# A change to a kernel

A Trainium2 kernel in raw Bass. Each change is traced through the code before it is run; then its result is given, and at the end why.

## The inputs

From the reference program:

~~~python
D_MODEL = 1024
BATCH = 1
SEQ = 2048
DEPTH = 1
DEC_BATCH = 8
DEC_SEQ = 1
PAST_LEN = 16384
PAGE_SIZE = 128
MIX_W = D_MODEL
H_A = D_MODEL // 256
DK = 128
DV = 128
W_A = H_A * DV
QKV_DIM = 2 * H_A * DK + H_A * DV
CONV_W = 4
DN_CHUNK = 64
W_B = MIX_W - W_A
H_B = 4
DH_B = W_B // H_B
GM_CHUNK = 128
D_FF = 4 * D_MODEL
OFF_G = QKV_DIM
OFF_A = OFF_G + W_A
OFF_B = OFF_A + H_A
OFF_U = OFF_B + H_A
OFF_V = OFF_U + W_B
PROJ_DIM = OFF_V + W_B
EPS = 1e-6
kernel_name = "hymba_gdn_gmlp_decode_step"
_drawn_inputs = setup_inputs
def setup_inputs(seed: int = 0) -> dict:
    key = jax.random.key(seed)
    ks = jax.random.split(key, 20)
    f32 = jnp.float32
    def nrm(k, shape, scale):
        return jax.random.normal(k, shape, f32) * scale
    dt = jnp.exp(jax.random.uniform(ks[8], (DEPTH, H_A), f32, math.log(1e-3), math.log(1e-1)))
    return {
        'x_prompt': nrm(ks[0], (BATCH, SEQ, D_MODEL), 1.0),
        'x_sample': nrm(ks[1], (DEC_BATCH, DEC_SEQ, D_MODEL), 1.0),
        'state_delta': nrm(ks[2], (DEPTH, DEC_BATCH, H_A, DK, DV), 0.05),
        'state_conv': nrm(ks[3], (DEPTH, DEC_BATCH, CONV_W - 1, QKV_DIM), 1.0),
        'norm_mix_g': 1.0 + nrm(ks[4], (DEPTH, D_MODEL), 0.05),
        'w_in': nrm(ks[5], (DEPTH, D_MODEL, PROJ_DIM), D_MODEL ** -0.5),
        'conv_w': nrm(ks[6], (DEPTH, CONV_W, QKV_DIM), CONV_W ** -0.5),
        'A_log': jnp.log(jax.random.uniform(ks[7], (DEPTH, H_A), f32, 1.0, 16.0)),
        'dt_bias': dt + jnp.log(-jnp.expm1(-dt)),
        'o_norm_g': 1.0 + nrm(ks[9], (DEPTH, DV), 0.05),
        'v_norm_g': 1.0 + nrm(ks[10], (DEPTH, W_B), 0.05),
        'w_s': nrm(ks[11], (DEPTH, H_B, GM_CHUNK, GM_CHUNK), GM_CHUNK ** -0.5),
        'b_s': 1.0 + nrm(ks[12], (DEPTH, H_B, GM_CHUNK), 0.1),
        'w_o': nrm(ks[13], (DEPTH, MIX_W, D_MODEL), MIX_W ** -0.5),
        'norm_ffn_g': 1.0 + nrm(ks[14], (DEPTH, D_MODEL), 0.05),
        'w_up': nrm(ks[15], (DEPTH, D_MODEL, D_FF), D_MODEL ** -0.5),
        'w_down': nrm(ks[16], (DEPTH, D_FF, D_MODEL), D_FF ** -0.5),
        'norm_f_g': 1.0 + nrm(ks[17], (D_MODEL,), 0.05),
    }
def setup_inputs(seed=0):
    import zlib
    import numpy as np
    out = dict(_drawn_inputs(seed))
    spreads = {}
    factors = {'o_norm_g': 3.177}
    for name, (base, spread) in spreads.items():
        noise = np.random.default_rng([zlib.crc32(name.encode()), seed]).standard_normal(out[name].shape)
        drawn = base * np.exp(spread * noise) if base else spread * noise
        out[name] = __import__('jax').numpy.asarray(drawn.astype(out[name].dtype))
    for name, factor in factors.items():
        out[name] = (out[name] * factor).astype(out[name].dtype)
    return out
~~~

## The kernel

This version passes the check below. Parts that the changes do not touch are left out, as marked.

~~~python
import itertools
from contextlib import ExitStack
import concourse.bass as bass
from concourse import mybir
F32 = mybir.dt.float32
F32R = mybir.dt.float32r
I32 = mybir.dt.int32
ALU = mybir.AluOpType
ACT = mybir.ActivationFunctionType
AX = mybir.AxisListType
P = 128
D = 1024
KT = D // P
T = 2048
NCH = T // P
NS = 8
TW = T + NS
H = 4
DK = 128
HW = H * DK
QKV = 3 * HW
OFF_A = QKV + HW
# ... lines 23 to 28 left out
def head(ap, h, w=P):
    return ap[:, h * w:(h + 1) * w]
def heads(ap, n=H):
    return ap.rearrange("p (h d) -> p h d", h=n)
# ... lines 33 to 36 left out
def wait(eng, sem, value):
    if isinstance(value, int) and value <= 0:
        return
    eng.wait_ge(sem, value)
# ... lines 41 to 49 left out
def rsqrt(eng, sem, base, r, m, tmp, fused=False):
# ... lines 51 to 68 left out
    rsqrt(dve, sem, base, r, m, tmp, fused=True)
# ... lines 70 to 74 left out
        last = pe.matmul(out, wh, xh, start=False, stop=stop and k == n - 1, skip_group_check=skip)
    return last
class Stats:
    def __init__(self, c, st, tag, junk, cols=NBT):
        self.c, self.junk = c, junk
        self.ss, self.ms, self.rt, self.rs = (st.sb(tag + n, [P, cols]) for n in ("ss", "ms", "rt", "rs"))
        self.squared, self.ms_made, self.refined = c.sem(tag + "squared"), c.sem(tag + "ms_made"), c.sem(tag + "refined")
    def square(self, act, m, col, src, r=P):
        wait(act, self.squared, m)
        act.activation(self.junk[0:r, :], src, ACT.Square, accum_out=self.ss[0:r, col:col + 1]).then_inc(self.squared, 1)
    def scales(self, eng, pair, col, n=2, r=P):
        eng.wait_ge(self.squared, pair * 2 + n)
        cols = slice(col, col + n)
# ... lines 88 to 90 left out
    def scaled(self, eng, pair, col, out, src, gain, r=P):
        eng.wait_ge(self.refined, (pair + 1) * RSQRT_STEPS)
        return eng.scalar_tensor_tensor(out=out, in0=src, scalar=self.rs[0:r, col:col + 1], in1=gain[0:r, :],
                                        op0=ALU.mult, op1=ALU.mult)
class Shared:
    pass
class Stage:
    def __init__(self, nc, stack):
        self.nc, self.stack = nc, stack
    def sb(self, name, shape, dt=F32):
        return self.stack.enter_context(self.nc.sbuf_tensor(name, shape, dt))
# ... lines 102 to 148 left out
HALF = P // 2
# ... lines 150 to 171 left out
    out, done, j = {t: [] for t in tiles}, 0, 1
# ... lines 173 to 259 left out
        self.c, self.io, self.bank, self.ga_exp = c, io, bank, ga_exp
# ... lines 261 to 290 left out
        rows = (slice(0, EARLY_ROWS), slice(EARLY_ROWS, HALF))[part]
# ... lines 292 to 311 left out
        c, s, nm, bank = self.c, self.s, self.nm[n % 2], self.bank[n % 2]
# ... lines 313 to 318 left out
        dve.tensor_scalar(self.ms[:], self.ss[:], EPS, None, ALU.add).then_inc(s["ms_made"], 1)
# ... lines 320 to 341 left out
        rows, cols = HALF - 1 - j, j
# ... lines 343 to 351 left out
    nc, sem, psum = c.nc, c.sem, c.psum
    st = Stage(nc, stack)
    sb = st.sb
    h_hi = sb("h_hi", [P, KT, TW], F32R)
    h_lo = sb("h_lo", [P, KT, TW], F32R)
    w_raw = c.up_room[:].rearrange("p (a k q) -> p a k q", a=2, k=KT)
    w_hi = [sb(f"w_hi{i}", [P, KT, P], F32R) for i in range(2)]
    w_lo = [sb(f"w_lo{i}", [P, KT, P], F32R) for i in range(2)]
# ... lines 360 to 365 left out
    xn = room[:, 0:2 * D].rearrange("p (a d) -> p a d", a=2)
# ... lines 367 to 369 left out
    c.both = sb("ab_both", [AB, 2 * H])
# ... lines 371 to 379 left out
    squared, ms_made, refined, xn_made = sem("n_squared"), sem("n_ms_made"), sem("n_refined"), sem("n_xn_made")
    turned, hi_made, lo_made = sem("n_turned"), sem("n_hi_made"), sem("n_lo_made")
# ... lines 382 to 645 left out
            def turn(i):
                r = rows_of(i)
                eng.wait_ge(xn_made, i + 1)
                for half in range(2):
                    n = 2 * i + half
                    wait(eng, lo_made, n - 2)
                    for q in range(4):
                        last = eng.transpose(n_banks[n % 3][:, q * r:(q + 1) * r],
                                             xn[0:r, i % 2, (4 * half + q) * P:(4 * half + q + 1) * P], c.ident[0:r, 0:r])
                    last.then_inc(turned, 1)
# ... lines 656 to 705 left out
    nc, sem, psum = c.nc, c.sem, c.psum
    loaded, masked, turned, copied = sem("ws_loaded"), sem("ws_masked"), sem("ws_turned"), sem("ws_copied")
# ... lines 708 to 715 left out
        eng.affine_select(out=ws, in_=ws, compare_op=ALU.is_ge, fill=0.0, base=0,
                          pattern=[[0, H], [-1, P]], channel_multiplier=1).then_inc(masked, 1)
# ... lines 718 to 726 left out
NHB = H * NS
UNITS_S = NHB // 4
class SampleRows:
# ... lines 730 to 737 left out
        self.rsqrt = sem("s_rsqrt")
# ... lines 739 to 750 left out
        self.bank, self.turned = c.psum[6], c.psum[7]
# ... lines 752 to 756 left out
        for half in range(2):
# ... lines 758 to 815 left out
        c, cols = self.c, slice(half * 512, (half + 1) * 512)
# ... lines 817 to 860 left out
        c, s, own, bank = self.c, self.s, self.own, self.bank
# ... lines 862 to 868 left out
        cols = slice(0, 2 * NHB + NS)
        dve_rsqrt(dve, self.rsqrt, 0, self.rs[:, cols], self.ms[:, cols], self.rt[:, cols])
    def dve_rows(self, dve):
        s, bank = self.s, self.bank
# ... lines 873 to 898 left out
        dve.tensor_tensor(self.sq[:, 0:NHB], self.o[:], self.o[:], ALU.mult).then_inc(s["o_squared"], 1)
# ... lines 900 to 905 left out
        cols = slice(0, NHB)
# ... lines 907 to 917 left out
        cols = slice(half * 512, (half + 1) * 512)
# ... lines 919 to 923 left out
    def dve_update(self, dve, u, bank):
        dve.wait_ge(self.s["outer_ready"], u + 1)
        for i in range(4):
            n = 4 * u + i
            ins = dve.scalar_tensor_tensor(out=self.state(n), in0=self.state(n), scalar=self.eg[:, n:n + 1], in1=head(bank, i),
# ... lines 929 to 934 stand in the diff
    nc, sem, psum = c.nc, c.sem, c.psum
# ... lines 936 to 943 left out
    def two(name, shape=(P, HW), dt=F32):
# ... lines 945 to 966 left out
    S, ga = c.S, c.ga
    rows = SampleRows(c, io, st)
    rows.dmask = [t[0:NHB, :] for t in (gb, braw, vt, c.v_gain, U, w, av, vbn)]
    first_rows = c.xn_room[:].rearrange("p (a d) -> p a d", d=D)
    first_up = c.up_room[:].rearrange("p (a k q) -> p a k q", a=2, k=KT)
# ... lines 972 to 974 left out
    names = """kt_loaded qt_loaded0 qt_loaded1 v_loaded gate_loaded vb_loaded ut_loaded gb_loaded t64_loaded0 t64_loaded1 n21_loaded0 n21_loaded1 xres_loaded0 xres_loaded1
# ... lines 976 to 982 stand in the diff
    s = {n: sem("m_" + n) for n in names}
    pv = io["p_dram"].rearrange("(f p) t -> p f t", p=P)
    tv = io["t_dram"].rearrange("(b h c) (i j) -> b c i h j", b=2, h=H, j=HALF)
    rows_of = lambda n: slice(n * P, (n + 1) * P)
# ... lines 987 to 990 left out
    def turn(pe, bank, src):
        for h in range(H):
            last = pe.transpose(head(bank, h), head(src, h), c.ident[:])
        return last
    def by_head(pe, bank, lhsT, rhs, opens=True, closes=True, group=False):
        for h in range(H):
            last = pe.matmul(head(bank, h), head(lhsT, h), head(rhs, h), start=(h == 0 if group else True) and opens,
                             stop=(h == H - 1 if group else True) and closes, skip_group_check=group)
        return last
    def pe_out(pe, o, half, part):
        hi, lo, bank, cols = oT_hi[o % 2], oT_lo[o % 2], (bG, bH)[half], slice(half * 512, (half + 1) * 512)
# ... lines 1002 to 1012 left out
        last = three_pass(pe, bank, [(hi[:, k, :], lo[:, k, :], c.wo_hi[:, k, cols], c.wo_lo[:, k, cols])
# ... lines 1014 to 1016 left out
    def pe_pass(pe, n):
# ... lines 1018 to 1059 left out
        if F:
# ... lines 1061 to 1072 left out
            for h in range(H):
                last = pe.matmul(head(bY[0:HALF, :], h, HALF), head(N21[f % 2][HALF:P, :], h, HALF), head(U, h)[HALF:P, HALF:P],
# ... lines 1075 to 1078 left out
        if F:
# ... lines 1080 to 1082 left out
            for h in range(H):
                last = pe.matmul(head(bY[0:HALF, :], h, HALF), head(T64[f % 2][0:HALF, :], h, HALF), head(xs[:, :], h, HALF),
# ... lines 1085 to 1087 left out
        cols = slice(half * 512, (half + 1) * 512)
# ... lines 1089 to 1092 left out
        dve.tensor_tensor(x1[o % 2][:, cols], (bG, bH)[half], xres[o % 2][:, cols], ALU.add).then_inc(s["x1_made"], 1)
# ... lines 1094 to 1123 left out
            dve.tensor_tensor(ob[:], bF, c.b_row[:], ALU.add).then_inc(s["ob_sum"], 1)
# ... lines 1125 to 1150 left out
            dve.tensor_scalar(ms[:, H:H + 1], ss8[:], 1.0 / HW, EPS, ALU.mult, ALU.add).then_inc(s["ms_made"], 1)
# ... lines 1152 to 1156 left out
            dve.tensor_tensor(heads(oa[:]), heads(bO), along(rs[:, 0:H]), ALU.mult).then_inc(s["oa_part"], 1)
# ... lines 1158 to 1163 left out
            dve.tensor_tensor(heads(av[:]), heads(vt[:]), along(c.alpha[:, f, :]), ALU.mult).then_inc(s["av_made"], 1)
            dve.wait_ge(s["q_squared"], f + 1)
            dve.tensor_scalar(epsq[f % 2][:], ssq[:], EPS, DK * EPS, ALU.add, ALU.mult).then_inc(s["epsq_made"], 1)
# ... lines 1167 to 1173 left out
            dve.tensor_copy(heads(U[0:HALF, :])[:, :, HALF:P], heads(bY[0:HALF, 0:H * HALF])).then_inc(s["u_final"], 1)
# ... lines 1175 to 1295 left out
    def load_w_o(sp, k):
        wait(sp, wo_lo_made, k - WO_ROOMS + 1)
        at = WO_ORDER[k] * P
# ... lines 1299 to 1350 left out
    with nc.Block() as block:
# ... lines 1352 to 1374 left out
        def _(pe):
            rows.pe_sums(pe)
            for n in range(PASSES):
# ... lines 1378 to 1390 left out
                if n == NCH:
# ... lines 1392 to 1394 left out
                    pe.wait_ge(s["ob_sum"], NCH)
# ... lines 1396 to 1398 left out
            for u in (6, 7):
                pe.wait_ge(rows.s["updated"], u - 3)
                rows.pe_outer(pe, u, outer_banks[u])
# ... lines 1402 to 1407 stand in the diff
            dve.memset(U[:], 0.0).then_inc(s["zeroed"], 1)
# ... lines 1409 to 1433 left out
        def _(act):
# ... lines 1435 to 1437 left out
            for n in range(PASSES + 1):
# ... lines 1439 to 1441 left out
                if n == 1:
                    for k in range(KT):
                        cut_w_o_hi(act, k)
                    rows.act_delta(act)
                if n == 2:
# ... lines 1447 to 1452 stand in the diff
            for n in range(PASSES):
# ... lines 1454 to 1456 left out
                if n == NCH - 1:
                    for u, names in enumerate((("dif_made", "eg_made"), ("pt_b",), ("av_made",), ("vbn_made",))):
# ... lines 1459 to 1471 left out
TH = 344
NBL = 3
PAIRS = FF // (2 * P)
STEPS = NBL * PAIRS
K7 = 7
A_KS, B_KS = (0, 2, 4, 6), (1, 3, 5)
RAW_KS = (0, 1, 6)
# ... lines 1479 to 1490 stand in the diff
SQUARED = {x: n for n, x in enumerate([x for x in SEQ if x[1] in (1, 4, 5, 6)])}
ROWS0 = 6
# ... lines 1493 to 1518 left out
def ffn(c, io, stack):
    nc, sem, psum = c.nc, c.sem, c.psum
# ... lines 1521 to 1526 left out
    ns_ss, ns_ms, ns_rt, ns_rs = (sb("ns_" + x, [P, 1]) for x in ("ss", "ms", "rt", "rs"))
    with ExitStack() as up_stack:
        us = Stage(nc, up_stack)
        ub = lambda name, shape, dt=F32: us.sb("f_" + name, shape, dt)
        hraw = ub("h_raw", [P, KT, 2 * TH])
        tbuf = ub("t_buf", [P, 4 * 2 * TH])
        hc = ub("h_cut", [P, K7, 2, 4, TH], F32R)
# ... lines 1534 to 1553 left out
    xn = c.xn_room[:].rearrange("p (a d) -> p a d", d=D)
# ... lines 1555 to 1557 left out
    h_sum = [by_k(c.xn_room[:, 0:T4]), by_k(c.xn_room[:, T4:2 * T4]), by_k(tbuf[:, 0:T4]), by_k(tbuf[:, T4:2 * T4])]
    stage = [tbuf[:, i * D:(i + 1) * D].rearrange("p (k q) -> p k q", k=KT) for i in range(2)]
    z_flat = z[:].rearrange("p a b t -> p (a b t)")
    early_rows = [z_flat[:, i * D:(i + 1) * D] for i in range(2)]
    z_in = [xn[:, i, :].rearrange("p (q t) -> p q t", q=2) for i in range(4)] + [gain.rearrange("p (q t) -> p q t", q=2), spare[:]]
    z_s1 = c.up_room[:, 0:D].rearrange("p (q t) -> p q t", q=2)
    dn_t1 = c.up_room[:, D:2 * D].rearrange("p (q t) -> p q t", q=2)
    s_acc = c.x_s_room
# ... lines 1566 to 1572 stand in the diff
        f_squared fms_made f_refined fms_made_d f_refined_d fin_made y_stored""".split()
    s = {nm: sem("f_" + nm) for nm in names}
    up_loaded = [s["up_loaded0"], s["up_loaded1"]]
    row_loaded = [s[f"row_loaded{i}"] for i in range(4)]
    staged = [s["staged0"], s["staged1"]]
# ... lines 1578 to 1601 left out
    def h_quarter(half, t):
        return hraw[:, 4 * half:4 * half + 4, t * TH:(t + 1) * TH]
    def h_source(k):
        return {0: h_quarter(0, 0), 1: h_quarter(1, 0), 2: h_sum[1], 3: h_sum[0], 4: h_sum[2], 5: h_quarter(1, 1), 6: h_sum[3]}[k]
    def z_of(u, k):
        a, t = {1: (0, 0), 4: (1, 1), 5: (0, 1), 6: (1, 0)}[k]
        return z[:, u % 2, a, t * TH:(t + 1) * TH]
# ... lines 1609 to 1615 stand in the diff
        return z_in[Z_SLOTS[m][q]]
# ... lines 1617 to 1626 left out
    with nc.Block() as block:
        @block.sync
        def _(eng):
            def load_up(u):
                p = u % PAIRS
                eng.dma_start(up_raw[u % 2][:, 0], w_up[:, :, 2 * p * P:(2 * p + 1) * P]).then_inc(up_loaded[u % 2], 16)
                eng.dma_start(up_raw[u % 2][:, 1, 0:4], w_up[:, 0:4, (2 * p + 1) * P:(2 * p + 2) * P]).then_inc(up_loaded[u % 2], 16)
            def load_a22(u):
                p = u % PAIRS
                eng.dma_start(a22[u % 3], w_up[:, 4:8, (2 * p + 1) * P:(2 * p + 2) * P]).then_inc(a22_loaded[u % 3], 16)
            def load_row(i):
# ... lines 1638 to 1651 stand in the diff
                else:
                    cols, w = LATER[i] * P - HT0, P
                eng.dma_start(hT[:, :, cols:cols + w], stage[i % 2][:, :, 0:w], allow_slow_non_contiguous=True).then_inc(staged[i % 2], 16)
            def load_h(b):
# ... lines 1656 to 1662 stand in the diff
            def store_z(u, a):
                b, p = u // PAIRS, u % PAIRS
                cols = slice(b * 2 * TH, (b + 1) * 2 * TH)
                eng.wait_ge(s["squared"], SQUARED[(u, 5 + a)] + 1)
                eng.dma_start(zT[2 * p + a, :, cols], z[:, u % 2, a, :]).then_inc(z_stored[u % 2][a], 16)
            def load_z(m, q):
                g, ch, slot = m // 2, m % 2, Z_SLOTS[m][q]
                t, a = q // 2, q % 2
                last = (1 + ch) * PAIRS + 2 * g
                for u in (last, last + 1):
# ... lines 1673 to 1679 stand in the diff
                            eng.wait_ge(z_stored[i][j], 8 * STEPS)
# ... lines 1681 to 1685 left out
                cols = slice(ch * D + t * 512, ch * D + (t + 1) * 512)
                eng.dma_start(z_in[slot], zT4[g, a, :, :, cols]).then_inc(z_loaded[slot], 16)
            def load_dn(g, q):
                if g:
                    eng.wait_ge(s["dn_lo"], K7 * (g - 1) + {0: 2, 1: 4, 2: 6, 3: 5}[q] + 1)
# ... lines 1691 to 1697 stand in the diff
                last = 2 * PAIRS + 2 * g
                for u in (last, last + 1):
# ... lines 1700 to 1712 left out
            for i in range(2):
                eng.dma_start(early_rows[i], io["x1_dram"][(4 + i) * P:(5 + i) * P, :]).then_inc(s["early_loaded"], 16)
# ... lines 1715 to 1722 stand in the diff
                if k == 5 and u + 3 < STEPS:
                    eng.wait_ge(s["w_lo"], AT[(u, 6)] + 1)
# ... lines 1725 to 1775 left out
        def _(pool):
            def sum_up(u):
# ... lines 1778 to 1782 left out
                pool.tensor_tensor(tile(0), quarter(u, 1, 0), quarter(u, 1, 1), ALU.add).then_inc(s["w_sum"], 1)
                if u:
                    pool.wait_ge(s["w_lo"], AT[(u - 1, 2)] + 1)
                pool.wait_ge(s["w_sum"], 4 * u + 1)
                pool.tensor_tensor(tile(1), tile(0), quarter(u, 0, 0), ALU.subtract).then_inc(s["w_sum"], 1)
                if u:
                    pool.wait_ge(s["w_lo"], AT[(u - 1, 4)] + 1)
                pool.tensor_tensor(tile(2), quarter(u, 0, 0), quarter(u, 1, 0), ALU.subtract).then_inc(s["w_sum"], 1)
                if u:
# ... lines 1792 to 1807 stand in the diff
                            (h_quarter(1, 0), h_sum[1]))[i]
                pool.tensor_tensor(h_sum[i][:, half], one[:, half], two[:, half], ALU.subtract).then_inc(s["h_sum_p"], 1)
# ... lines 1810 to 1847 left out
            def sum_dn_second(g):
                pool.wait_ge(s["dn_lo"], K7 * g + 1)
                pool.wait_ge(s["dn_sum"], 4 * g + 2)
                pool.tensor_tensor(b11, b22, dn_t1, ALU.subtract).then_inc(s["dn_sum"], 1)
            def sum_dn_last(g):
                pool.wait_ge(s["dn_lo"], K7 * g + 2)
# ... lines 1854 to 1862 stand in the diff
            pool.wait_ge(s["ns_made"], 1)
            rsqrt(pool, s["ns_refined"], 0, ns_rs[0:n, :], ns_ms[0:n, :], ns_rt[0:n, :])
            pool.tensor_scalar(row_ms[:], c.x1_ss[:, NBT:], 1.0 / D, EPS, ALU.mult, ALU.add).then_inc(s["row_ms_made"], 1)
            pool.wait_ge(s["row_ms_made"], 1)
            rsqrt(pool, s["row_refined"], 0, c.x1_rs[:, NBT:], row_ms[:], row_rt[:])
            for u in range(2, STEPS):
# ... lines 1869 to 1897 left out
        def _(act):
            def w_cut_hi(at):
                u, k = SEQ[at]
                if k == 6:
                    act.wait_ge(a22_loaded[u % 3], 16 * (u // 3 + 1))
                elif k in RAW_KS:
                    act.wait_ge(up_loaded[u % 2], 32 * (u // 2 + 1))
                else:
                    act.wait_ge(s["w_sum"], 4 * u + {3: 1, 2: 2, 4: 3, 5: 4}[k])
# ... lines 1907 to 1936 stand in the diff
                act.activation(stage[i % 2][:, 0:4, 0:r], heads(turn_bank(ROWS0 + i, 0)[:, 0:4 * r]), ACT.Copy).then_inc(s["ht_a"], 1)
            def copy_part(u, k):
                act.wait_ge(s["done"], AT[(u, k)] + 1)
                if u:
                    act.wait_ge(s["squared"], SQUARED[(u - 1, {0: 1, 2: 5, 3: 4}[k])] + 1)
                act.activation(part_of(k), bank_b(u) if k == 3 else bank_a(u), ACT.Copy).then_inc(s["copied"], 1)
            def square_z(u, k):
# ... lines 1944 to 1950 left out
                act.wait_ge(s["relued"], SQUARED[(u, k)] + 1)
                act.activation(z_of(u, k), part_of(k), ACT.Square).then_inc(s["squared"], 1)
            def z_cut_hi(m, k):
                tick = K7 * m + k
                if tick >= 3:
                    act.wait_ge(s["y_ready"], 2 * (tick - 3) + 2)
# ... lines 1957 to 1963 stand in the diff
                else:
                    act.wait_ge(s["z_sum"], 4 * m + {3: 1, 4: 2, 2: 3, 5: 4}[k])
                act.activation(ring[tick % 3][:, 0], z_source(m, k), ACT.Copy).then_inc(s["z_hi"], 1)
            def dn_cut_hi(g, k):
# ... lines 1968 to 1974 stand in the diff
                    act.wait_ge(s["done"], len(SEQ))
                    if k >= 3:
                        for i, j in itertools.product(range(2), range(2)):
                            act.wait_ge(z_stored[i][j], 8 * STEPS)
# ... lines 1979 to 1983 left out
            def zs_cut_hi(g):
                act.wait_ge(s["zs_sum"], 2 * g + 2)
                wait(act, s["s_ready"], 2 * (g - 1))
                act.activation(zs[:, g % 2, :, 0:n], zs_raw[:, g % 2], ACT.Copy).then_inc(s["zs_hi"], 1)
            def square_row(row, col, src):
                r = src.shape[0]
# ... lines 1990 to 2008 stand in the diff
                    square_z(*SEQ[tick - 1])
# ... lines 2010 to 2013 left out
                if u % PAIRS == PAIRS - 1 and u + 1 < STEPS:
# ... lines 2015 to 2050 left out
        def _(dve):
            def w_cut_lo(at):
                u, k = SEQ[at]
# ... lines 2054 to 2068 stand in the diff
                if i == 0:
                    dve.wait_ge(s["early_loaded"], 32)
                dve.scalar_tensor_tensor(out=early_rows[i], in0=early_rows[i], scalar=c.x1_rs[:, 4 + i:5 + i], in1=gain,
                                         op0=ALU.mult, op1=ALU.mult).then_inc(s["rows_scaled"], 1)
            def scale_later(i):
# ... lines 2074 to 2080 stand in the diff
                if LATER[i] == NBT:
                    dve.wait_ge(s["row_refined"], RSQRT_STEPS)
                dve.wait_ge(row_loaded[i % 4], 16 * (i // 4 + 1))
                dve.scalar_tensor_tensor(out=out, in0=out, scalar=c.x1_rs[:, LATER[i]:LATER[i] + 1], in1=gain,
                                         op0=ALU.mult, op1=ALU.mult).then_inc(s["rows_scaled"], 1)
# ... lines 2086 to 2088 left out
                dve.tensor_tensor(part_of(k), bank_a(u) if k == 4 else bank_b(u), part_of(k), ALU.add).then_inc(s["summed"], 1)
# ... lines 2090 to 2119 left out
            def root(i, row, after):
                cols = slice(row, after)
                dve.wait_ge(s["f_squared"], after + 1)
                dve.tensor_scalar(fms[:, cols], fss[:, cols], 1.0 / D, EPS, ALU.mult, ALU.add).then_inc(s["fms_made_d"], 1)
                dve.wait_ge(s["fms_made_d"], i + 1)
# ... lines 2125 to 2149 stand in the diff
                    sum_part(u, k)
# ... lines 2151 to 2154 left out
                if u % PAIRS == PAIRS - 1 and u + 1 < STEPS:
# ... lines 2156 to 2194 left out
            for i, row in ((1, 12), (2, 14)):
                root(i, row, row + 2)
                finish(row)
# ... lines 2198 to 2225 stand in the diff
                if k == 1 and u >= 3:
                    pe.wait_ge(s["summed"], SUMMED[(u - 3, 5)] + 1)
                if k in (2, 4, 5):
# ... lines 2229 to 2237 stand in the diff
                tick = K7 * m + k
# ... lines 2239 to 2246 left out
                for j in range(4):
# ... lines 2248 to 2252 left out
                    last = three_pass(pe, dbank(m, k, j), [(cut[:, 0, q, cols], cut[:, 1, q, cols], by[:, 0, q, :], by[:, 1, q, :])
# ... lines 2254 to 2256 left out
            def sample(g):
                pe.wait_ge(s["zs_lo"], g + 1)
                pe.wait_ge(s["y_added"], 2 * (K7 * 2 * g + 5) + 2)
                for d in range(2):
                    pairs = [(k, q, f) for q in range(2) for k, f in (((5, 4 + q), (4, 6 + q)) if d else ((0, 2 * q), (1, 2 * q + 1)))]
                    bank = psum[6 + d]
                    for i, (k, q, f) in enumerate(pairs):
# ... lines 2264 to 2270 left out
                        else:
# ... lines 2272 to 2284 stand in the diff
                down(m, k)
                if m % 2 == 0 and k == 6:
                    sample(m // 2)
def build(nc, named):
    with ExitStack() as stack:
# ... lines 2290 to 2298 left out
        def done(*stacks):
# ... lines 2300 to 2317 left out
        c.banks = stack.enter_context(nc.psum_tensor("bank", [P, 8 * 512], F32))
        c.psum = [c.banks[:, i * 512:(i + 1) * 512] for i in range(8)]
        keep = Stage(nc, stack)
        c.ident = keep.sb("ident", [P, P])
        c.x_s_room = keep.sb("x_s", [HALF, D])
        c.x_s = c.x_s_room[0:NS, :]
        c.x1_ss, c.x1_rs = keep.sb("x1_ss", [P, NCH]), keep.sb("x1_rs", [P, NCH])
        c.xn_room = keep.sb("xn", [P, 4 * D])
# ... lines 2326 to 2349 left out
                c.S = k2.sb("S", [P, HW])
# ... lines 2351 to 2385 left out
~~~

## The check

Each version is built for the chip and then run in the instruction-level simulator with its race detector on. The run must end, and the outputs must be finite and agree with the reference within bounds. A version can fail by a data race, a semaphore race, a deadlock, NaN or inf, wrong values, a read of memory that it has not written, or a refusal by the build. The simulator fills memory that was never written with NaN and refuses most reads of bytes that still belong to an earlier tile.

## Change 1, to the kernel above

~~~diff
--- before.py
+++ after.py
@@ -929,6 +929,8 @@
                                            op0=ALU.mult, op1=ALU.add)
         ins.then_inc(self.s["updated"], 1)
 PASSES = NCH + 2
+TURNED_AHEAD = ((0, 0), (0, 1), (1, 0), (1, 1), (2, 0))
+FIRST_BANKS = ((6, 7), (3, 4), (2, 5), (6, 7), (4, 5), (6, 7))
 WO_ROOMS = 4
 WO_ORDER = [*range(H, KT), *range(H)]
 def mix(c, io, stack):
@@ -976,7 +978,7 @@
         x1_stored0 x1_stored1 delta_stored         zeroed
         pt_v pt_g pt_b pt_q pt_k qk_ready x_ready y_ready p_ready gm_ready w_ready o_ready sd_ready oT_ready wo_ready
         row_loaded0 row_loaded1 row_loaded2 row_loaded3 ffn_gain_loaded up_loaded0 up_loaded1 rows_made
-        x1_made oTa_lo oTb_lo ob_sum u_turned u_final r_made ms_made rsqrt epsq_made vbn_made av_made
+        first_turned x1_made oTa_lo oTb_lo ob_sum u_turned u_final r_made ms_made rsqrt epsq_made vbn_made av_made
         qkm_made oa_part s_updated
         xs_made oTa_hi oTb_hi eg_made v_copied g_copied q_squared vb_squared kd_made e_made w_made o_squared
         oa_made dif_made sel_made ob_made qe_made gg_made""".split()
@@ -1402,6 +1404,16 @@
             for half in range(2):
                 pe.wait_ge(rows.s["updated"], 5 + half)
                 rows.pe_project(pe, half, y_banks[half])
+            pe.wait_ge(s["x1_made"], 2 * NCH)
+            pe.wait_ge(rows.s["updated"], UNITS_S)
+            pe.wait_ge(s["oa_part"], NCH)
+            pe.wait_ge(s["o_squared"], NCH)
+            for i, half in TURNED_AHEAD:
+                pe.wait_ge(s["rows_made"], i + 1)
+                for k in range(4):
+                    last = pe.transpose(head(psum[FIRST_BANKS[i][half]], k), first_rows[:, i, (4 * half + k) * P:(4 * half + k + 1) * P],
+                                        c.ident[:])
+                last.then_inc(s["first_turned"], 1)
         @block.vector
         def _(dve):
             dve.memset(S[:], 0.0).then_inc(s["zeroed"], 1)
@@ -1447,6 +1459,7 @@
                     rows.act_outputs(act)
             for half in range(2):
                 rows.act_low(act, half, y_banks[half], y_low[half])
+            act.wait_ge(s["first_turned"], len(TURNED_AHEAD))
         @block.gpsimd
         def _(pool):
             pool.wait_ge(c.tb_stored, 32)
@@ -1479,12 +1492,14 @@
 def place(x):
     u, k = x
     if u == 0:
-        return (0, 2, 6, 4, 8, 10, 12)[k]
-    if u == 1:
-        return (2.4, 2.7, 11, 13, 15, 17, 19)[k]
+        return (0, 1, 6, 4, 8, 10, 12)[k]
+    if (u, k) in ((1, 0), (1, 1), (2, 0)):
+        return 1 + 0.4 * u + 0.2 * k
     return 7 * u + 2 * k
 SEQ = sorted(itertools.product(range(STEPS), range(K7)), key=place)
-H_FIRST = (0, 1, 3, 2, 4, 5, 6)
+H_FIRST = (0, 1, 3, 2, 5, 4, 6)
+FIRST_HI_AT = {0: 3, 1: 2, 2: 5, 4: 4, 6: 6}
+FIRST_LO_AT = {1: 3, 2: 2, 3: 5, 4: 4, 6: 6}
 AT = {x: n for n, x in enumerate(SEQ)}
 COPIED = {x: n for n, x in enumerate([x for x in SEQ if x[1] in (0, 2, 3)])}
 SUMMED = {x: n for n, x in enumerate([x for x in SEQ if x[1] in (1, 4, 5)])}
@@ -1566,7 +1581,7 @@
     s_low = dn_raw[0:n, 0].rearrange("p q t -> p (q t)")
     row_junk = dn_raw[:, 1].rearrange("p q t -> p (q t)")
     names = """up_loaded0 up_loaded1 a22_loaded0 a22_loaded1 a22_loaded2 early_loaded row_loaded0 row_loaded1 row_loaded2 row_loaded3 fgain_loaded h_loaded
-        rows_scaled turned ht_a ht_d staged0 staged1 pads_made h_sum_d h_sum_p h_hi h_lo w_sum w_hi w_lo done copied summed squared relued
+        rows_scaled turned h0_hi h0_lo ht_a ht_d staged0 staged1 pads_made h_sum_d h_sum_p h_hi h_lo w_sum w_hi w_lo done copied summed squared relued
         z_stored00 z_stored01 z_stored10 z_stored11 s_squared ns_made ns_refined row_ms_made row_refined
         z_sum dn_sum z_hi z_lo dn_hi dn_lo y_ready y_added zs_loaded0 zs_loaded1 zs_sum zs_hi zs_lo zs_padded s_ready s_added
         low_moved s_summed s_final s_stored
@@ -1609,7 +1624,12 @@
     def part_of(k):
         return part[:, {0: 0, 1: 0, 2: 1, 5: 1, 3: 2, 4: 2, 6: 3}[k], :]
     def turn_bank(i, half):
-        return psum[4 + (2 * i + half) % 4] if i < ROWS0 else psum[6 + half]
+        return psum[FIRST_BANKS[i][half]] if i < ROWS0 else psum[6 + half]
+    def turned_by(i, half):
+        return 2 * i + half + 1 - len(TURNED_AHEAD)
+    def first_piece(i, half, x):
+        w = min(P, TH - i * P)
+        return hc[:, half, x, :, i * P:i * P + w], heads(turn_bank(i, half))[:, :, 0:w]
     def later_rows(i):
         return n if LATER[i] is None else P
     def z_slot(m, q):
@@ -1638,14 +1658,14 @@
                 if LATER[i] is None:
                     return
                 if i < 4:
-                    eng.wait_ge(s["h_lo"], K7)
+                    eng.wait_ge(s["h_lo"], K7 - 2)
                 else:
-                    eng.wait_ge(s["turned"], 2 * (ROWS0 + i - 4) + 2)
+                    eng.wait_ge(s["turned"], turned_by(ROWS0 + i - 4, 1))
                 row = LATER[i] * P
                 eng.dma_start(xn[:, i % 4, :], io["x1_dram"][row:row + P, :]).then_inc(row_loaded[i % 4], 16)
             def store_turned(i):
                 eng.wait_ge(s["ht_a"], ROWS0 + i + 1)
-                eng.wait_ge(s["ht_d"], ROWS0 + i + 1)
+                eng.wait_ge(s["ht_d"], ROWS0 - 3 + i + 1)
                 if LATER[i] is None:
                     eng.wait_ge(s["pads_made"], 1)
                     cols, w = T - HT0, 2 * n
@@ -1656,7 +1676,7 @@
                 if b == 1:
                     eng.wait_ge(staged[0], 16 * 6)
                     eng.wait_ge(staged[1], 16 * 6)
-                eng.wait_ge(s["h_lo"], K7 * b)
+                eng.wait_ge(s["h_lo"], K7 * b - 2)
                 for half in range(2):
                     at = b * 2 * TH - HT0
                     eng.dma_start(hraw[:, 4 * half:4 * half + 4, :], hT[:, 4 * half:4 * half + 4, at:at + 2 * TH]).then_inc(s["h_loaded"], 16)
@@ -1673,7 +1693,7 @@
                     eng.wait_ge(z_stored[u % 2][a], 16 * (u // 2 + 1))
                 before = z_loads_before(m, q)
                 if not before:
-                    eng.wait_ge(s["h_lo"], K7 * NBL)
+                    eng.wait_ge(s["h_lo"], K7 * NBL - 2)
                     if slot == 5:
                         eng.wait_ge(s["squared"], SQUARED[(STEPS - 1, 6)] + 1)
                         for i, j in itertools.product(range(2), range(2)):
@@ -1691,7 +1711,7 @@
                     if q == 0:
                         eng.wait_ge(s["dn_sum"], 4 * g)
                 else:
-                    eng.wait_ge(s["h_lo"], K7 * NBL)
+                    eng.wait_ge(s["h_lo"], K7 * NBL - 2)
                 a, d = q // 2, q % 2
                 eng.dma_start(dn_raw[:, q], w_down[g, a, :, :, d * 512:(d + 1) * 512]).then_inc(dn_loaded[q], 16)
             def load_zs(g):
@@ -1715,8 +1735,11 @@
             load_up(1)
             load_a22(1)
             load_a22(2)
+            eng.wait_ge(s["w_lo"], AT[(0, 1)] + 1)
+            eng.wait_ge(s["w_sum"], 4)
+            load_up(2)
             for tick, (u, k) in enumerate(SEQ):
-                if k == 2 and u + 2 < STEPS:
+                if k == 2 and 0 < u < STEPS - 2:
                     eng.wait_ge(s["w_lo"], AT[(u, 1)] + 1)
                     eng.wait_ge(s["w_sum"], 4 * u + 4)
                     load_up(u + 2)
@@ -1792,16 +1815,12 @@
                     pool.wait_ge(s["w_lo"], AT[(u - 1, 5)] + 1)
                 pool.wait_ge(s["w_sum"], 4 * u + 2)
                 pool.tensor_tensor(tile(3), quarter(u, 0, 1), tile(1), ALU.subtract).then_inc(s["w_sum"], 1)
-            def first_sums():
-                pool.tensor_tensor(h_sum[2], h_quarter(1, 1), h_quarter(0, 1), ALU.subtract).then_inc(s["h_sum_p"], 1)
-                pool.wait_ge(s["h_sum_d"], 2)
-                pool.tensor_tensor(h_sum[3], h_quarter(1, 0), h_sum[1], ALU.subtract).then_inc(s["h_sum_p"], 1)
             def sum_h(b, x):
                 i, half = x // 2, slice(2 * (x % 2), 2 * (x % 2) + 2)
-                base = 2 + 8 * (b - 1)
+                base = 8 * (b - 1)
                 if x == 0:
                     pool.wait_ge(s["h_loaded"], 32 * b)
-                    pool.wait_ge(s["h_lo"], K7 * b)
+                    pool.wait_ge(s["h_lo"], K7 * b - 2)
                 if i in (1, 3):
                     pool.wait_ge(s["h_sum_p"], base + 2 * (i if i == 1 else 2) - 1 + x % 2)
                 one, two = ((h_quarter(0, 1), h_quarter(0, 0)), (h_quarter(1, 1), h_sum[0]), (h_quarter(1, 1), h_quarter(0, 1)),
@@ -1854,9 +1873,6 @@
                 pool.wait_ge(s["dn_sum"], 4 * g + 3)
                 pool.tensor_tensor(b21, b21, b11, ALU.subtract).then_inc(s["dn_sum"], 1)
             sum_up(0)
-            pool.wait_ge(s["ht_a"], ROWS0)
-            pool.wait_ge(s["ht_d"], ROWS0)
-            first_sums()
             sum_up(1)
             pool.wait_ge(s["s_squared"], 1)
             pool.tensor_scalar(ns_ms[0:n, :], ns_ss[0:n, :], 1.0 / D, EPS, ALU.mult, ALU.add).then_inc(s["ns_made"], 1)
@@ -1907,30 +1923,42 @@
                 if at >= K7:
                     act.wait_ge(s["done"], at - K7 + 1)
                 act.activation(wc[:, at % K7, 0], w_source(u, k), ACT.Copy).then_inc(s["w_hi"], 1)
+            def first_hi_piece(i, half):
+                out, src = first_piece(i, half, 0)
+                wait(act, s["turned"], turned_by(i, half))
+                act.activation(out, src, ACT.Copy).then_inc(s["h0_hi"], 1)
             def first_h_cut_hi(k):
-                if k == 0:
-                    act.wait_ge(s["ht_a"], 3)
-                elif k in (1, 5):
-                    act.wait_ge(s["ht_d"], 3 if k == 1 else ROWS0)
-                elif k in (2, 3):
-                    act.wait_ge(s["h_sum_d"], {3: 1, 2: 2}[k])
+                if k == 5:
+                    act.wait_ge(s["ht_a"], ROWS0)
+                    act.wait_ge(s["ht_d"], ROWS0 - 3)
                 else:
-                    act.wait_ge(s["h_sum_p"], {4: 1, 6: 2}[k])
+                    act.wait_ge(s["h_sum_d"], {3: 1, 2: 2, 4: 3, 6: 4}[k])
                 act.activation(hc[:, k, 0], h_source(k), ACT.Copy).then_inc(s["h_hi"], 1)
             def h_cut_hi(b, k):
                 act.wait_ge(s["done"], AT[(b * PAIRS - 1, k)] + 1)
                 act.wait_ge(s["h_loaded"], 32 * b)
                 if k in (2, 3, 4, 6):
-                    act.wait_ge(s["h_sum_p"], 2 + 8 * (b - 1) + {3: 2, 2: 4, 4: 6, 6: 8}[k])
+                    act.wait_ge(s["h_sum_p"], 8 * (b - 1) + {3: 2, 2: 4, 4: 6, 6: 8}[k])
                 act.activation(hc[:, k, 0], h_source(k), ACT.Copy).then_inc(s["h_hi"], 1)
             def move_first(i):
-                act.wait_ge(s["turned"], 2 * i + 1)
                 w = min(P, 2 * TH - i * P)
-                act.activation(hraw[:, 0:4, i * P:i * P + w], heads(turn_bank(i, 0))[:, :, 0:w], ACT.Copy).then_inc(s["ht_a"], 1)
+                cols = slice(i * P, i * P + w)
+                if i < 3:
+                    act.wait_ge(s["h0_lo"], 3 + i + 1)
+                if i < 2:
+                    at = FIRST_BANKS[i][0] * 512
+                    act.activation(hraw[:, :, cols], c.banks[:, at:at + D].rearrange("p (k q) -> p k q", k=KT), ACT.Copy).then_inc(s["ht_a"], 1)
+                    return
+                if i == 2:
+                    act.wait_ge(s["turned"], turned_by(2, 1))
+                    act.activation(hraw[:, 4:8, cols], heads(turn_bank(2, 1))[:, :, 0:w], ACT.Copy)
+                else:
+                    act.wait_ge(s["turned"], turned_by(i, 0))
+                act.activation(hraw[:, 0:4, cols], heads(turn_bank(i, 0))[:, :, 0:w], ACT.Copy).then_inc(s["ht_a"], 1)
             def move_later(i):
                 r = later_rows(i)
-                act.wait_ge(s["turned"], 2 * (ROWS0 + i) + 1)
-                act.wait_ge(s["h_lo"], K7)
+                act.wait_ge(s["turned"], turned_by(ROWS0 + i, 0))
+                act.wait_ge(s["h_lo"], K7 - 2)
                 wait(act, staged[i % 2], 16 * (i // 2))
                 if LATER[i] is None:
                     act.activation(stage[i % 2][:, :, n:2 * n], heads(c.ident[:, 0:KT * n], KT), ACT.Copy, scale=0.0).then_inc(s["pads_made"], 1)
@@ -1957,7 +1985,7 @@
                 elif tick:
                     act.wait_ge(s["done"], len(SEQ))
                 else:
-                    act.wait_ge(s["h_lo"], K7 * NBL)
+                    act.wait_ge(s["h_lo"], K7 * NBL - 2)
                 if k in (0, 1, 6):
                     q = {0: 0, 1: 1, 6: 3}[k]
                     act.wait_ge(z_loaded[Z_SLOTS[m][q]], 16 * (z_loads_before(m, q) + 1))
@@ -1968,7 +1996,7 @@
                 if g:
                     act.wait_ge(s["y_ready"], 2 * (K7 * (2 * g - 1) + k) + 2)
                 elif k == 0:
-                    act.wait_ge(s["h_lo"], K7 * NBL)
+                    act.wait_ge(s["h_lo"], K7 * NBL - 2)
                 elif k == 1:
                     act.wait_ge(s["done"], len(SEQ) - 3)
                 else:
@@ -1990,19 +2018,21 @@
                 wait(act, s["f_squared"], row if row < 8 else 8 if row == NCH else row + 1)
                 act.activation(row_junk[0:r, :], src, ACT.Square, accum_out=fss[0:r, col:col + 1]).then_inc(s["f_squared"], 1)
             w_cut_hi(0)
-            act.activation(tbuf[0:n, 0:D], c.x_s[:], ACT.Square, accum_out=ns_ss[0:n, :]).then_inc(s["s_squared"], 1)
+            for half in range(2):
+                for i in range(3):
+                    first_hi_piece(i, half)
+            w_cut_hi(1)
             for i in range(3):
                 move_first(i)
-            first_h_cut_hi(0)
-            w_cut_hi(1)
-            first_h_cut_hi(1)
-            for i in range(3, ROWS0):
+            w_cut_hi(2)
+            move_first(3)
+            w_cut_hi(3)
+            act.activation(tbuf[0:n, 0:D], c.x_s[:], ACT.Square, accum_out=ns_ss[0:n, :]).then_inc(s["s_squared"], 1)
+            for i in (4, 5):
                 move_first(i)
-            w_cut_hi(2)
-            w_cut_hi(3)
             for tick, (u, k) in enumerate(SEQ):
-                if tick < 5:
-                    first_h_cut_hi(H_FIRST[tick + 2])
+                if tick in FIRST_HI_AT:
+                    first_h_cut_hi(FIRST_HI_AT[tick])
                 if tick + LEAD < len(SEQ):
                     w_cut_hi(tick + LEAD)
                 if tick and SEQ[tick - 1] in SQUARED:
@@ -2054,15 +2084,30 @@
                 dve.wait_ge(s["w_hi"], at + 1)
                 dve.tensor_tensor(wc[:, at % K7, 1], w_source(u, k), wc[:, at % K7, 0].bitcast(F32), ALU.subtract).then_inc(s["w_lo"], 1)
             def h_cut_lo(b, k):
-                dve.wait_ge(s["h_hi"], K7 * b + (k if b else H_FIRST.index(k)) + 1)
+                dve.wait_ge(s["h_hi"], K7 * b - 2 + (k if b else H_FIRST.index(k)) + 1)
                 dve.tensor_tensor(hc[:, k, 1], h_source(k), hc[:, k, 0].bitcast(F32), ALU.subtract).then_inc(s["h_lo"], 1)
+            def first_lo_piece(i, half):
+                out, src = first_piece(i, half, 1)
+                dve.wait_ge(s["h0_hi"], 3 * half + i + 1)
+                dve.tensor_tensor(out, src, first_piece(i, half, 0)[0].bitcast(F32), ALU.subtract).then_inc(s["h0_lo"], 1)
+            def first_sum(i):
+                if i == 0:
+                    dve.wait_ge(s["ht_a"], ROWS0)
+                    dve.wait_ge(s["ht_d"], ROWS0 - 3)
+                if i in (1, 3):
+                    dve.wait_ge(s["h_sum_d"], i)
+                if i == 2:
+                    dve.wait_ge(s["s_squared"], 1)
+                one, two = ((h_quarter(0, 1), h_quarter(0, 0)), (h_quarter(1, 1), h_sum[0]), (h_quarter(1, 1), h_quarter(0, 1)),
+                            (h_quarter(1, 0), h_sum[1]))[i]
+                dve.tensor_tensor(h_sum[i], one, two, ALU.subtract).then_inc(s["h_sum_d"], 1)
             def move_first(i):
-                dve.wait_ge(s["turned"], 2 * i + 2)
+                dve.wait_ge(s["turned"], turned_by(i, 1))
                 w = min(P, 2 * TH - i * P)
                 dve.tensor_copy(hraw[:, 4:8, i * P:i * P + w], heads(turn_bank(i, 1))[:, :, 0:w]).then_inc(s["ht_d"], 1)
             def move_later(i):
                 r = later_rows(i)
-                dve.wait_ge(s["turned"], 2 * (ROWS0 + i) + 2)
+                dve.wait_ge(s["turned"], turned_by(ROWS0 + i, 1))
                 wait(dve, staged[i % 2], 16 * (i // 2))
                 dve.tensor_copy(stage[i % 2][:, 4:8, 0:r], heads(turn_bank(ROWS0 + i, 1)[:, 0:4 * r])).then_inc(s["ht_d"], 1)
             def scale_early(i):
@@ -2074,7 +2119,7 @@
                 out = xn[:, i % 4, :]
                 if LATER[i] is None:
                     dve.wait_ge(s["ns_refined"], RSQRT_STEPS)
-                    dve.wait_ge(s["turned"], 2 * (ROWS0 + i - 4) + 2)
+                    dve.wait_ge(s["turned"], turned_by(ROWS0 + i - 4, 1))
                     dve.scalar_tensor_tensor(out=out[0:n, :], in0=c.x_s[:], scalar=ns_rs[0:n, :], in1=gain[0:n, :],
                                              op0=ALU.mult, op1=ALU.mult).then_inc(s["rows_scaled"], 1)
                     return
@@ -2125,25 +2170,22 @@
                 dve_rsqrt(dve, s["f_refined_d"], i * DVE_RSQRT_STEPS, frs[:, cols], fms[:, cols], frt[:, cols])
                 dve.wait_ge(s["f_refined_d"], (i + 1) * DVE_RSQRT_STEPS)
             w_cut_lo(0)
-            for i in range(3):
-                move_first(i)
+            for half in range(2):
+                for i in range(3):
+                    first_lo_piece(i, half)
+            w_cut_lo(1)
             scale_early(0)
-            h_cut_lo(0, 0)
+            w_cut_lo(2)
             scale_early(1)
-            w_cut_lo(1)
-            h_cut_lo(0, 1)
+            w_cut_lo(3)
             for i in range(3, ROWS0):
                 move_first(i)
-            dve.wait_ge(s["ht_a"], ROWS0)
-            dve.tensor_tensor(h_sum[0], h_quarter(0, 1), h_quarter(0, 0), ALU.subtract).then_inc(s["h_sum_d"], 1)
-            dve.wait_ge(s["ht_d"], ROWS0)
-            dve.wait_ge(s["h_sum_d"], 1)
-            dve.tensor_tensor(h_sum[1], h_quarter(1, 1), h_sum[0], ALU.subtract).then_inc(s["h_sum_d"], 1)
-            w_cut_lo(2)
-            w_cut_lo(3)
+            first_sum(0)
             for tick, (u, k) in enumerate(SEQ):
-                if tick < 5:
-                    h_cut_lo(0, H_FIRST[tick + 2])
+                if tick in FIRST_LO_AT:
+                    h_cut_lo(0, FIRST_LO_AT[tick])
+                if tick in (0, 3, 5):
+                    first_sum({0: 1, 3: 2, 5: 3}[tick])
                 if tick + LEAD < len(SEQ):
                     w_cut_lo(tick + LEAD)
                 if k in (1, 4, 5):
@@ -2198,28 +2240,33 @@
                 finish(row + 1)
         @block.tensor
         def _(pe):
-            def turn(i, src, r=P):
-                for half in range(2):
-                    for q in range(4):
-                        last = pe.transpose(turn_bank(i, half)[:, q * r:(q + 1) * r], src[0:r, (4 * half + q) * P:(4 * half + q + 1) * P],
-                                            c.ident[0:r, 0:r])
-                    last.then_inc(s["turned"], 1)
+            def turn(i, half, src, r=P):
+                for q in range(4):
+                    last = pe.transpose(turn_bank(i, half)[:, q * r:(q + 1) * r], src[0:r, (4 * half + q) * P:(4 * half + q + 1) * P],
+                                        c.ident[0:r, 0:r])
+                last.then_inc(s["turned"], 1)
             def turn_first(i):
-                wait(pe, s["ht_a"], i - 1)
-                wait(pe, s["ht_d"], i - 1)
+                pe.wait_ge(s["ht_a"], {3: 1, 4: 3, 5: 4}[i])
+                if i == 5:
+                    pe.wait_ge(s["ht_d"], 1)
                 if i >= 4:
                     pe.wait_ge(s["rows_scaled"], i - 3)
-                turn(i, xn[:, i, :] if i < 4 else early_rows[i - 4])
+                for half in range(2):
+                    turn(i, half, xn[:, i, :] if i < 4 else early_rows[i - 4])
             def turn_later(i):
                 pe.wait_ge(s["ht_a"], ROWS0 + i)
-                pe.wait_ge(s["ht_d"], ROWS0 + i)
+                pe.wait_ge(s["ht_d"], ROWS0 - 3 + i)
                 pe.wait_ge(s["rows_scaled"], 2 + i + 1)
-                turn(ROWS0 + i, xn[:, i % 4, :], later_rows(i))
+                for half in range(2):
+                    turn(ROWS0 + i, half, xn[:, i % 4, :], later_rows(i))
             def product(u, k):
                 b, tick = u // PAIRS, AT[(u, k)]
                 pe.wait_ge(s["w_lo"], tick + 1)
                 if u % PAIRS == 0:
-                    pe.wait_ge(s["h_lo"], K7 * b + (k if b else H_FIRST.index(k)) + 1)
+                    if b == 0 and k < 2:
+                        pe.wait_ge(s["h0_lo"], 3 * k + 3)
+                    else:
+                        pe.wait_ge(s["h_lo"], K7 * b - 2 + (k if b else H_FIRST.index(k)) + 1)
                 bank = bank_a(u) if k in A_KS else bank_b(u)
                 if k == 0 and u >= 3:
                     pe.wait_ge(s["squared"], SQUARED[(u - 3, 6)] + 1)
@@ -2229,9 +2276,11 @@
                     pe.wait_ge(s["copied"], COPIED[(u, {2: 0, 4: 2, 5: 3}[k])] + 1)
                 if k in (3, 6):
                     pe.wait_ge(s["summed"], SUMMED[(u, {3: 1, 6: 4}[k])] + 1)
+                if (u, k) == (1, 0):
+                    pe.wait_ge(s["ht_a"], 3)
                 if (u, k) == (2, 0):
                     pe.wait_ge(s["ht_a"], ROWS0)
-                    pe.wait_ge(s["ht_d"], ROWS0)
+                    pe.wait_ge(s["ht_d"], ROWS0 - 3)
                 three_pass(pe, bank, [(wc[:, tick % K7, 0, x, :], wc[:, tick % K7, 1, x, :], hc[:, k, 0, x, :], hc[:, k, 1, x, :]) for x in range(4)],
                            start=k in (0, 1, 3), stop=True, skip=True).then_inc(s["done"], 1)
             def down(m, k):
@@ -2272,13 +2321,14 @@
                             low()
                             last = both()
                     last.then_inc(s["s_ready"], 1)
-            for i in range(4):
-                turn_first(i)
+            turn(2, 1, xn[:, 2, :])
             for tick, (u, k) in enumerate(SEQ):
                 if tick in TURN_AT:
                     turn_later(TURN_AT[tick])
                 if tick == 1:
+                    turn_first(3)
                     turn_first(4)
+                if tick == 2:
                     turn_first(5)
                 product(u, k)
             for m, k in DSEQ:
~~~

### Trace

**1. Inventory, in diff order.**
- Constants: TURNED_AHEAD (5 pairs), FIRST_BANKS (6 pairs); new mix semaphore first_turned.
- mix PE tail: four new waits, then transposes of first_rows into banks 6, 7, 3, 4, 2. mix ACT tail waits first_turned 5.
- place, H_FIRST, FIRST_HI_AT, FIRST_LO_AT: new product and cut order. New ffn semaphores h0_hi, h0_lo.
- turn_bank uses FIRST_BANKS; turned_by and first_piece (hc[:, half]) are new.
- sync: h_lo thresholds fall by 2, ht_d by 3; load_up(2) moves ahead of the loop.
- Pool: first_sums is gone, sum_h base drops by 2.
- ACT: first_hi_piece; move_first reads two banks; the square of x_s moves.
- DVE: first_lo_piece, first_sum, thresholds.
- - PE: turn per half, new turn_first waits, (1,0) and (2,0) waits, turns moved to ticks 1 and 2.

**2. SEQ by hand.** Keys give ticks 0 (0,0), 1 (0,1), 2 (1,0), 3 (1,1), 4 (2,0), 5 (0,3), 6 (0,2), 7 (0,4), 8 (0,5), 9 (1,2), 10 (0,6), 11 (1,3), 12 (1,4), 13 (2,1), 14 (1,5), 15 (2,2). Each u keeps 0, 1, 3, 2 or 0, 1, 2, 3, with bank_a and bank_b handled by `copied` and `summed`. AT, COPIED, SUMMED and SQUARED are derived from SEQ, so their counts follow it.

**3. Do the h_lo and h_hi counts agree?** Block 0 now cuts only 3, 2, 5, 4, 6 on these semaphores: five increments. `K7 * b - 2 + H_FIRST.index(k) + 1` gives 1, 2, 3, 4, 5 for k = 3, 2, 5, 4, 6. Block 1, k = 0 gives 6; the last block ends at 19 = `K7 * NBL - 2`. Load_h(1) waits 5. FIRST_HI_AT and FIRST_LO_AT both run in order 3, 2, 5, 4, 6. The counts close. Any h_lo wait in omitted lines cannot be checked.

**4. turned, ht_a, ht_d.** `turn(2, 1, ...)` makes turned 1; row 3 gives 2, 3; row 4 gives 4, 5; row 5 gives 6, 7. turned_by(2,1) = 4+1+1-5 = 1, (3,0) = 2, (5,1) = 7, (6,0) = 8: equal. ht_a gets one per row, six before later rows; ht_d gets rows 3–5 only, so `ROWS0 - 3` is 3. store_turned and turn_later use those bases.

**5. Are the ahead transposes ordered with their ffn readers?** ACT pieces (0..2, 0) and (0..1, 1) have turned_by ≤ 0, so `wait` skips. The ordering is `act.wait_ge(s["first_turned"], len(TURNED_AHEAD))`, five increments, one per pair. DVE waits `h0_hi` ≥ 3*half+i+1, which ACT raises after its own read. Thus DVE inherits the order. The rows are covered by `rows_made` ≥ i+1, up to 3.

**6. Are banks 2, 3, 4, 6, 7 free at the mix tail?** The PE waits x1_made 32 (bG, bH read by DVE), `updated` 8 (all outer banks read), oa_part 16 and o_squared 16 (bO's readers), and earlier ob_sum 16. The last x1_made also follows the earlier passes' DVE work in the queue. What remains is y_banks: `rows.act_low(act, half, y_banks[half], ...)` reads them with no wait between that and the transposes. The definition of y_banks is left out; banks 0, 1, 5 are the ones FIRST_BANKS avoids in this block. The printed lines show no overlap.

**7. First pieces.** TH = 344, so widths are 128, 128, 88. The destination hc[:, 0 or 1, x, :, 0:344] matches h_quarter(0,0) and h_quarter(1,0), the sources of k = 0 and 1. The product waits `h0_lo` 3 for k = 0 and 6 for k = 1, all three pieces each. DVE takes one PSUM input and one SBUF input, and writes SBUF, which the Trainium skill's PSUM page permits.

**8. Bank conflicts while moving.** That page warns that even two readers of one bank and quadrant collide. ACT move_first(0) reads banks 6 and 7 after h0_lo 4, when DVE has finished (0,0) and (0,1). Row 1 reads 3, 4 after h0_lo 5; row 2 reads 5 and 2 after 6. ACT's hi piece precedes the DVE read of the same bank by h0_hi, and ACT's next piece is in another bank. The two-bank slice runs 3072..4096 and 1536..2560, both within the tensor; the advanced page allows one instruction to read several banks.

**9. PE overwrites.** turn_first(3) writes 6, 7 after ht_a 1. Row 4 writes 4, 5 after ht_a 3; bank 5's read in row 2 has no increment, but ACT is strict FIFO and the following ACT instruction carries it. Row 5 writes 6, 7 after ht_a 4 and ht_d 1, both halves of row 3. The waits before (1,0) and (2,0) suit banks 2, 3 and 4, 5; bank_a and bank_b are not printed.

**10. Does the start deadlock?** PE: turn(2,1); (0,0) needs w_lo 1, h0_lo 3; turn 3; turn 4 needs ht_a 3 and rows_scaled 1; (0,1); turn 5. ACT: w0, six pieces, w1, moves 0–2, w2, move 3 (turned 2), w3, square, moves 4, 5. DVE: w0, six pieces, w1, scale 0, w2, scale 1, w3, moves 3–5, sum 0. Scale 0 needs w_hi 2, before ACT's moves. w3's low half needs w_hi 4, after move 3, which needs only turned 2. Every link points backwards.

**11. Loop ticks.** ACT tick 0 cuts k 3 on h_sum_d 1 (before the DVE loop); tick 1 k 2 on h_sum_d 2 (DVE tick 0); tick 4 k 4 on 3 (DVE tick 3); tick 6 k 6 on 4 (DVE tick 5). DVE lo cuts at 1, 2, 3, 4, 6 follow. With four cuts of lead, DVE tick 5 cuts (1,2), needing w_sum 6, which needs w_lo 7, met at DVE tick 2. No cycle. TURN_AT is not printed: a later row before tick 6 would wait on h_lo 5, now reached at DVE tick 6. Nothing printed places one there.

**12. load_up(2).** Tick 4 needs up_loaded[0] 64. Its load waits w_lo 2 and w_sum 4, covering both raw cuts and Pool's four sums of u = 0; k = 6 reads a22. The loop condition `0 < u < STEPS - 2` then loads 3 onward, so none is repeated.

**13. Aliased SBUF.** first_sum(0) writes xn 0..1375 after ht_a 6 and ht_d 3, so all rows are transposed. first_sum(2) writes tbuf after `s_squared` 1, covering the moved square's junk. early_rows lie in z: (0,1)'s square writes z_flat 0..343, row 4, turned before product (0,1). (1,1)'s writes 1376..1719, row 5, turned before product (1,0) on PE, whose matmuls complete in program order. load_row and load_h wait h_lo 5, after first_sum(3).

**14. Removed Pool code.** h_sum_p loses two increments; base 8*(b-1) and h_cut_hi use the same base. sum_h(1) follows h_lo 5, so it is ordered after DVE's sums.

**15. Weighing.** No printed line yields a fault. The riskiest new access is the mix-tail transposes into banks still being drained; the four waits close it for the printed readers, and ACT's first_turned wait closes the other side. The unseen y_banks and TURN_AT keep some doubt, towards a data race or a deadlock. The forecast is that the version passes.

Verdict before the run: it passes the check (chance of passing: 77 in 100).

### Result

The version passed the check.

## Why change 1 passed

A near version failed with a data race:

~~~text
PsumBankConflict: PSUM bank conflict (core 0): DVE READ(bank) and the earlier Activation READ(bank) both use PSUM bank 6, partitions 0-31, and nothing orders them: the earlier instruction is Activation instruction #647 and engine DVE is only synchronized with Activation instructions through #640.
Prior Instruction I-13426 : ACT Activation out=[dt.float32@f_h_raw_set:[[5504, 128], [688, 8], [1, 128]]] in=[dt.float32@bank_set+3072:[[4096, 128], [1, 1024]], 0, 1, 0] func=ActivationFunctionType.Copy  update:S[f_ht_a]++1
[cut]
~~~

From that version to this one (the hunks that bear on the fault; 11 others are left out):

~~~diff
--- before.py
+++ after.py
@@ -1582,5 +1582,5 @@
     row_junk = dn_raw[:, 1].rearrange("p q t -> p (q t)")
     names = """up_loaded0 up_loaded1 a22_loaded0 a22_loaded1 a22_loaded2 early_loaded row_loaded0 row_loaded1 row_loaded2 row_loaded3 fgain_loaded h_loaded
-        rows_scaled turned h0_hi ht_a ht_d staged0 staged1 pads_made h_sum_d h_sum_p h_hi h_lo w_sum w_hi w_lo done copied summed squared relued
+        rows_scaled turned h0_hi h0_lo ht_a ht_d staged0 staged1 pads_made h_sum_d h_sum_p h_hi h_lo w_sum w_hi w_lo done copied summed squared relued
         z_stored00 z_stored01 z_stored10 z_stored11 s_squared ns_made ns_refined row_ms_made row_refined
         z_sum dn_sum z_hi z_lo dn_hi dn_lo y_ready y_added zs_loaded0 zs_loaded1 zs_sum zs_hi zs_lo zs_padded s_ready s_added
@@ -1944,4 +1944,6 @@
                 w = min(P, 2 * TH - i * P)
                 cols = slice(i * P, i * P + w)
+                if i < 3:
+                    act.wait_ge(s["h0_lo"], 3 + i + 1)
                 if i < 2:
                     at = FIRST_BANKS[i][0] * 512
@@ -2088,7 +2090,5 @@
                 out, src = first_piece(i, half, 1)
                 dve.wait_ge(s["h0_hi"], 3 * half + i + 1)
-                ins = dve.tensor_tensor(out, src, first_piece(i, half, 0)[0].bitcast(F32), ALU.subtract)
-                if i == 2:
-                    ins.then_inc(s["h_lo"], 1)
+                dve.tensor_tensor(out, src, first_piece(i, half, 0)[0].bitcast(F32), ALU.subtract).then_inc(s["h0_lo"], 1)
             def first_sum(i):
                 if i == 0:
~~~

The easiest place to break is rows 0–2 of the start. Each of their PSUM banks is read by three engine operations: ACT's `first_hi_piece`, DVE's `first_lo_piece`, then ACT's `move_first`, whose rows 0 and 1 read two banks at once. The line that holds it is `act.wait_ge(s["h0_lo"], 3 + i + 1)`, fed by an `h0_lo` increment on every DVE piece. DVE's order is (0,0), (1,0), (2,0), (0,1), (1,1), (2,1), so 4, 5 and 6 mean both halves of row 0, 1 and 2 are read.

The near version lacked that wait, and its DVE pieces counted only at `i == 2`. Its message names the ACT copy from `bank_set+3072`, 1024 columns: banks 6 and 7, so row 0's move. The DVE reader is not printed. It is likely piece (0,0): DVE was synchronized through ACT #640, and counting back from #647 over `w_cut_hi(1)` and six pieces makes #640 the first high piece, the one `h0_hi` 1 covers.

The rule is in the message and on the PSUM page: two engines on one bank and quadrant collide, reads included. On a chip the page reports an error and wrong data; for this kernel that is not run. Rows 1 and 2 had the same gap, not run.

The trace in hindsight. The forecast was right. Step 8 decided it: it found the two-bank reads and closed each with `h0_lo` 4, 5 and 6, the wait whose absence failed the near version. Step 6 rested on the unseen `y_banks`, step 9 on the unseen `bank_a` and `bank_b`, step 11 on the unseen `TURN_AT` and `LEAD`, and step 13 on the unseen `T4` and shape of `z`. The pass settles, for the simulator, the doubts about a bank conflict at the mix tail and a deadlock at the start. It settles nothing about a chip.

To carry over. When a change lets ScalarE and VectorE both read transposes straight from PSUM, check every pair of their reads of one bank in both directions, for a wait or a barrier that orders the two.
